# A change to a kernel

A Trainium2 kernel in raw Bass. Each change is traced through the code before it is run; then its result is given, and at the end why.

## The inputs

From the reference program:

~~~python
D_MODEL = 2048
BATCH = 1
SEQ = 256
DEPTH = 2
HEAD_DIM = 128
ATTN_WIDTH = D_MODEL // 2
N_HEADS_A = ATTN_WIDTH // HEAD_DIM
IDX_HEADS = 16
IDX_DIM = 64
INDEX_TOPK = 256
Q_BLOCK = 128
REL_BUCKETS = 32
REL_MAX_DIST = 128
CONV_CH = D_MODEL // 2
CONV_WIDTH = 31
POOL_WINDOWS = (2, 4, 8, 16)
POOL_GROUPS = len(POOL_WINDOWS)
POOL_CH = D_MODEL // POOL_GROUPS
N_GROUPS = 4
EXPERTS_PER_GROUP = 4
N_EXPERTS = N_GROUPS * EXPERTS_PER_GROUP
EXPERT_FF = D_MODEL // 4
INNER_TOPK = 2
IN_SPLITS = (ATTN_WIDTH, HEAD_DIM, HEAD_DIM, IDX_HEADS * IDX_DIM, IDX_DIM, IDX_HEADS, 2 * CONV_CH)
IN_WIDTH = sum(IN_SPLITS)
MIX_WIDTH = ATTN_WIDTH + CONV_CH
N_EVEN = (DEPTH + 1) // 2
N_ODD = DEPTH // 2
NORM_EPS = 1e-6
kernel_name = "dsa_conformer_pool_hmoe_hybrid"
_drawn_inputs = setup_inputs
def setup_inputs(seed: int = 0) -> dict:
    key = jax.random.key(seed)
    ks = jax.random.split(key, 24)
    def nrm(k, shape, scale):
        return jax.random.normal(k, shape, jnp.float32) * scale
    def gain(k, shape):
        return 1.0 + 0.05 * jax.random.normal(k, shape, jnp.float32)
    return {
        "x": nrm(ks[0], (BATCH, SEQ, D_MODEL), 1.0),
        "rel_bias": nrm(ks[1], (REL_BUCKETS, N_HEADS_A), 0.5),
        "mix_norm_e": gain(ks[2], (N_EVEN, D_MODEL)),
        "w_in_e": nrm(ks[3], (N_EVEN, D_MODEL, IN_WIDTH), D_MODEL ** -0.5),
        "q_norm_e": gain(ks[4], (N_EVEN, HEAD_DIM)),
        "k_norm_e": gain(ks[5], (N_EVEN, HEAD_DIM)),
        "conv_w_e": nrm(ks[6], (N_EVEN, CONV_WIDTH, CONV_CH), CONV_WIDTH ** -0.5),
        "conv_b_e": nrm(ks[7], (N_EVEN, CONV_CH), 0.02),
        "conv_ln_g_e": gain(ks[8], (N_EVEN, CONV_CH)),
        "conv_ln_b_e": nrm(ks[9], (N_EVEN, CONV_CH), 0.02),
        "w_out_e": nrm(ks[10], (N_EVEN, MIX_WIDTH, D_MODEL), MIX_WIDTH ** -0.5),
        "mix_norm_o": gain(ks[11], (N_ODD, D_MODEL)),
        "pool_w_o": nrm(ks[12], (N_ODD, POOL_GROUPS, POOL_CH, POOL_CH), POOL_CH ** -0.5),
        "pool_scale_o": gain(ks[13], (N_ODD, D_MODEL)),
        "ffn_norm": gain(ks[14], (DEPTH, D_MODEL)),
        "router_group_w": nrm(ks[15], (DEPTH, D_MODEL, N_GROUPS), D_MODEL ** -0.5),
        "router_group_b": nrm(ks[16], (DEPTH, N_GROUPS), 0.01),
        "router_expert_w": nrm(ks[17], (DEPTH, D_MODEL, N_EXPERTS), D_MODEL ** -0.5),
        "router_expert_b": nrm(ks[18], (DEPTH, N_EXPERTS), 0.01),
        "w_gate": nrm(ks[19], (DEPTH, N_EXPERTS, D_MODEL, EXPERT_FF), D_MODEL ** -0.5),
        "w_up": nrm(ks[20], (DEPTH, N_EXPERTS, D_MODEL, EXPERT_FF), D_MODEL ** -0.5),
        "w_down": nrm(ks[21], (DEPTH, N_EXPERTS, EXPERT_FF, D_MODEL), EXPERT_FF ** -0.5),
    }
def setup_inputs(seed=0):
    import zlib
    import numpy as np
    out = dict(_drawn_inputs(seed))
    spreads = {}
    factors = {'q_norm_e': 2.822,
     'k_norm_e': 2.755,
     'conv_ln_b_e': 3.107,
     'router_group_b': 3.613,
     'router_expert_b': 4.706}
    for name, (base, spread) in spreads.items():
        noise = np.random.default_rng([zlib.crc32(name.encode()), seed]).standard_normal(out[name].shape)
        drawn = base * np.exp(spread * noise) if base else spread * noise
        out[name] = __import__('jax').numpy.asarray(drawn.astype(out[name].dtype))
    for name, factor in factors.items():
        out[name] = (out[name] * factor).astype(out[name].dtype)
    return out
~~~

## The kernel

This version passes the check below. Parts that the changes do not touch are left out, as marked.

~~~python
from contextlib import ExitStack
import numpy as np
import concourse.bass as bass
from concourse import mybir
ALU = mybir.AluOpType
ACT = mybir.ActivationFunctionType
F32 = mybir.dt.float32
I32 = mybir.dt.int32
F32R = mybir.dt.float32r
X = mybir.AxisListType.X
P = 128
D = 2048
SEQ = 256
NT = SEQ // P
KC = D // P
# ... lines 16 to 20 left out
CC = CCH // P
PAD = TAPS - 1
WINDOWS = (2, 4, 8, 16)
NG, EPG = 4, 4
# ... lines 25 to 35 left out
GG0 = 3408
KVW = 256
IKW = 80
RING = 6
BLK = 4 * 512
HALF = BLK // 2
SPLITS = 4
ROUND = NG * EPG * 12
PASS_BLOCKS = EPG * 12
UNITS = [(0, "g"), (0, "u"), (1, "g"), (0, "d"), (1, "u"), (2, "g"), (1, "d"), (2, "u"), (3, "g"), (2, "d"),
# ... lines 46 to 51 stand in the diff
CW_ROWS = TAPS * CC
CW_HALF = CW_ROWS // 2
def mixer0_jobs():
    jobs = [("kvi", (0, 1)), ("iq0", (4, 5)), ("kT", (6,)), ("iq1", (0, 1)), ("flip", (2, 3, 4, 5))]
    jobs += [(f"il{i}", (6 + i % 2,)) for i in range(12)]
    jobs += [("a0", (2, 3)), ("g0", (4, 5)), ("q0", (0, 1)), ("q1", (2, 3))]
    jobs += [(f"qT{i}", ((6, 7, 0, 1)[i],)) for i in range(4)]
    jobs += [("lg0", (6, 7)), ("lg1", (0, 1, 2, 3)), ("a1", (4, 5)), ("g1", (6, 7))]
    jobs += [(f"pT{i}", (i % 4,)) for i in range(6)]
    jobs += [(f"oT{i}", ((2, 3, 0, 1)[i],)) for i in range(4)]
# ... lines 62 to 66 left out
BANKS = dict(JOBS)
# ... lines 68 to 73 left out
    before = [n for n, banks in JOBS[:JOB_AT[name]] if bank in banks]
# ... lines 75 to 80 left out
def build(nc, a):
    x_in, out = a["x"], a["out"]
    ctx = ExitStack()
    with ctx:
# ... lines 85 to 88 left out
        x_sb = sb("x_sb", [P, NT, D])
        xn = sb("xn", [P, NT * D])
        split_hi = sb("split_hi", [P, SPLITS, HALF], F32R)
        split_lo = sb("split_lo", [P, SPLITS, HALF], F32R)
        cat = sb("cat", [P, 4 * D], F32R)
# ... lines 94 to 107 left out
        before = const_sb[:, P:2 * P]
# ... lines 109 to 114 left out
        def cut(at, *shape):
            n = int(np.prod(shape))
            assert at + n <= WORK, (at, n)
            flat = work[:, at:at + n]
            if len(shape) == 2:
                flat = flat.rearrange("p (a b) -> p a b", b=shape[1])
            if len(shape) == 3:
                flat = flat.rearrange("p (a b c) -> p a b c", b=shape[1], c=shape[2])
            return flat, at + n
        GAIN_AT = CC * (PAD + SEQ) + CC * SEQ
        gain, _ = cut(GAIN_AT, D)
# ... lines 126 to 162 left out
            return [cat[:, at + i * a * b:at + (i + 1) * a * b].rearrange("p (a b) -> p a b", b=b) for i in range(2)]
        hT = cat_cut(0, KC, SEQ)
        convT = cat_cut(0, CC, SEQ)
        attnT = cat_cut(2 * D, HEADS, SEQ)
        dT = cat_cut(0, KC, SEQ)
        hgT = cat_cut(0, KC, P)
        actT = cat_cut(2 * D, FC, P)
        y = [cat[:, (2 + i) * D:(3 + i) * D] for i in range(2)]
        scale_bc, o2 = cut(8020, D)
# ... lines 172 to 177 stand in the diff
        pick, o3 = cut(o3, NT, P)
        comb_now, o3 = cut(o3, NT, EPG)
        comb_slot, o3 = cut(o3, EPG)
        lgt, o3 = cut(o3, NT, 20)
        oneh, o3 = cut(o3, NT, NG)
        sel1, o3 = cut(o3, NT, NG)
        sel2, o3 = cut(o3, NT, NG)
        t4a, o3 = cut(o3, NT, NG)
        t4b, o3 = cut(o3, NT, NG)
# ... lines 187 to 196 left out
        assert o3 <= GAIN_AT
# ... lines 198 to 201 left out
        npass_i = sb("npass_i", [P, 4], I32)
        ps = ctx.enter_context(nc.psum_tensor("ps", [P, 8, 512], F32))
# ... lines 204 to 216 left out
        x_stored = sem("x_stored")
# ... lines 218 to 221 left out
        x_ready = sem("x_ready")
# ... lines 223 to 272 left out
        gain_in = sem("gain_in")
        tap_made = sem("tap_made")
        diag_done = sem("diag_done")
        gained = sem("gained")
        squared = sem("squared")
        pooled_hi = sem("pooled_hi")
        pool_in = [sem(f"pool_in{s}") for s in range(NG)]
        moe = []
        for l in range(2):
            moe.append({n: sem(f"{n}_{l}") for n in (
# ... lines 283 to 289 stand in the diff
        def in_block(kq, col, n):
            return lambda slot: [(ring[:, slot, 0:4 * n].rearrange("p (k n) -> p k n", k=4),
                                  w_in[:, 4 * kq:4 * kq + 4, col:col + n])]
        def kvi_block(kq):
            def parts(slot):
                out = []
                for h in range(2):
                    rows = slice(4 * kq + 2 * h, 4 * kq + 2 * h + 2)
                    mid, end = h * HALF + 2 * KVW, h * HALF + 2 * (KVW + IKW)
                    out.append((ring[:, slot, h * HALF:mid].rearrange("p (k n) -> p k n", k=2), w_in[:, rows, K0:K0 + KVW]))
                    out.append((ring[:, slot, mid:end].rearrange("p (k n) -> p k n", k=2), w_in[:, rows, IK0:IK0 + IKW]))
# ... lines 301 to 323 left out
        def unit_done(eng, l, p, e, kind):
            eng.wait_ge(moe[l]["used"], p * (2 * PASS_BLOCKS) + (8 * (UNITS.index((e, kind)) + 1) + SPLITS))
# ... lines 326 to 346 left out
        def _(sp):
            for t in range(NT):
                sp.dma_start(x_sb[:, t, :], x_in[0, t * P:(t + 1) * P, :]).then_inc(x_loaded[t], 16)
            sp.dma_start(gain, a["mix_norm_e"].partition_broadcast(P)).then_inc(gain_in, 16)
            def small_loads():
                for dst, name in ((rel_sb, "rel_bias"), (one_hot, "one_hot")):
                    sp.dma_start(dst, a[name]).then_inc(rows_in, 16)
                row = lambda name, n: a[name][0].rearrange("(c p) -> c p", p=P)
                for at, src, n in ((V_CB, row("conv_b_e", CC), CC), (V_LG, row("conv_ln_g_e", CC), CC),
                                   (V_LB, row("conv_ln_b_e", CC), CC), (V_QN, a["q_norm_e"], 1),
                                   (V_KN, a["k_norm_e"], 1)):
                    sp.dma_start(vec_rows[at:at + n, 0, :], src).then_inc(rows_in, 16)
                taps = a["conv_w_e"][0].rearrange("w (c p) -> (w c) p", p=P)
                for h in range(2):
                    sp.dma_start(vec_rows[0:CW_HALF, 1 + h, :], taps[h * CW_HALF:(h + 1) * CW_HALF, :]).then_inc(rows_in, 16)
                for l in range(2):
                    sp.dma_start(router_w[:, l, :, 0:NG], a["router_group_w"][l].rearrange("(p k) g -> p k g", k=KC)) \
                        .then_inc(const_in, 16)
                    sp.dma_start(router_w[:, l, :, NG:20], a["router_expert_w"][l].rearrange("(p k) g -> p k g", k=KC)) \
                        .then_inc(const_in, 16)
                    sp.dma_start(router_b[:, l, 0:NG], a["router_group_b"][l:l + 1, :].partition_broadcast(P)) \
                        .then_inc(const_in, 16)
                    sp.dma_start(router_b[:, l, NG:20], a["router_expert_b"][l:l + 1, :].partition_broadcast(P)) \
                        .then_inc(const_in, 16)
            for b, parts in enumerate(mixer_blocks):
# ... lines 372 to 374 left out
                if b >= RING:
                    sp.wait_ge(mixer_lo, 2 * (b - RING + 1))
                for dst, src in parts(s):
                    sp.dma_start(dst, src).then_inc(mixer_in[s], 16)
            def load_moe(l, g, j):
                sp.dma_start(ring[:, moe_slot(l, j):moe_slot(l, j) + 1, :], moe_source(l, g, j)) \
                    .then_inc(moe[l]["in"][moe_slot(l, j)], 16)
            def stream_round(l, base):
                split = moe[l]["lo"]
                with sp.Fori(0, NG - 1) as g:
                    for j in range(RING, PASS_BLOCKS):
                        sp.wait_ge(split, g * (2 * PASS_BLOCKS) + 2 * (base + j - RING + 1))
                        if UNITS[j // 4] == (0, "d") and j % 4 == 0:
                            sp.sem_inc(down_started, 1)
                        load_moe(l, g, j)
                    for j in range(RING):
                        sp.wait_ge(split, g * (2 * PASS_BLOCKS) + 2 * (base + PASS_BLOCKS + j - RING + 1))
                        load_moe(l, g + 1, j)
                for j in range(RING, PASS_BLOCKS):
                    sp.wait_ge(split, 2 * ((NG - 1) * PASS_BLOCKS + base + j - RING + 1))
                    load_moe(l, NG - 1, j)
            for l in range(2):
                for j in range(RING):
                    owner = MOE0[l] + j - RING
                    if l == 0:
                        sp.wait_ge(mixer_lo, 2 * (owner + 1))
                    elif owner < POOL0:
                        sp.wait_ge(moe[0]["lo"], splits_more + 2 * (owner - MOE0[0] + 1))
                    else:
                        sp.wait_ge(pool_lo, 2 * (owner - POOL0 + 1))
                    load_moe(l, 0, j)
                stream_round(l, 0)
                sp.wait_ge(moe[l]["route_done"], 1)
                more = sp.value_load(npass_i[0:1, 2 * l + 1:2 * l + 2], min_val=0, max_val=NG)
                with sp.If(more > 0):
                    for j in range(RING):
                        sp.wait_ge(moe[l]["lo"], 2 * (ROUND + j - RING + 1))
                        load_moe(l, 0, j)
                    stream_round(l, ROUND)
                if l == 0:
                    splits_more = more * (2 * PASS_BLOCKS)
                    for g in range(NG):
                        sp.wait_ge(moe[0]["lo"], splits_more + 2 * (ROUND - RING + g + 1))
# ... lines 418 to 426 stand in the diff
                pool.wait_ge(sq_done, NT * (i + 1))
                nc.gpsimd.tensor_scalar(meansq[:, i], sumsq[:, i], 1.0 / D, EPS, ALU.mult, ALU.add) \
                    .then_inc(ms_done, 1)
                pool.wait_ge(ms_done, i + 1)
                nc.gpsimd.tensor_tensor(rstd[:, i], meansq[:, i], minus_half[:, 0:NT], ALU.pow) \
                    .then_inc(rstd_done, 1)
            def head_root(n, dst, tmp, src, width):
                nc.gpsimd.tensor_scalar(tmp, src, 1.0 / HD, EPS, ALU.mult, ALU.add).then_inc(head_ms, 1)
                pool.wait_ge(head_ms, n + 1)
                nc.gpsimd.tensor_tensor(dst, tmp, minus_half[:, 0:width], ALU.pow).then_inc(head_rs, 1)
# ... lines 437 to 442 left out
            def convolve(c, first, last):
# ... lines 444 to 448 left out
                for w in range(first, last):
# ... lines 450 to 455 left out
                    step(nc.gpsimd.tensor_tensor(conv[:, c, :], tap_out[:, w % 2, :], before, ALU.add))
# ... lines 457 to 460 left out
            for i in range(2):
                convolve(POOL_CHUNKS[0], 16 * i, (16, TAPS)[i])
                for t in range(NT):
                    pool.wait_ge(hsq_done, NT * i + t + 1)
                    heads = slice(4 * i, 4 * i + 4)
                    head_root(1 + NT * i + t, hrs[:, t, heads], hms[:, t, heads], hsq[:, t, heads], 4)
            convolve(POOL_CHUNKS[1], 0, TAPS)
            for n in range(SHARED_TAPS):
                c, w = SHARED_CHUNKS[n % 2], n // 2
                pool.wait_ge(tap_made, n + 1)
                if w:
                    pool.wait_ge(pool_step, steps[0] - 1)
                before = conv[:, c, :] if w else vec_sb[:, V_CB + c:V_CB + c + 1].to_broadcast([P, SEQ])
# ... lines 474 to 482 stand in the diff
                return nc.scalar.activation(out, in_, ACT.Copy, scale=scale)
            act.dma_start(const_sb[:], a["const"]).then_inc(ident_in, 16)
            def norm(i):
                if i:
                    act.wait_ge(x_ready, i)
                else:
                    act.wait_ge(x_loaded[1], 16)
                nc.scalar.activation(xn[:, D:2 * D], x_sb[:, 1, :], ACT.Square,
                                     accum_out=sumsq[:, i, 1:2]).then_inc(sq_done, 1)
# ... lines 492 to 498 left out
            def split_to(end):
                for u in range(at[0], end):
# ... lines 501 to 505 left out
                    copy(split_hi[:, u % SPLITS, 0:n], raw_half(b % RING, u % 2, n)).then_inc(mixer_hi, 1)
                at[0] = end
            def split_past(name, more):
                split_to(STREAM_END[name] + more)
            for q in range(8):
                t, kq = q // 4, q % 4
                act.wait_ge(xT_done, q + 1)
                copy(hT[0][:, 4 * kq:4 * kq + 4, t * P:(t + 1) * P],
# ... lines 514 to 516 left out
            copy(vec_sb[:, 0:V_LG], ps[:, 2, 0:V_LG])
            copy(vec_sb[:, V_LG:V_QN], ps[:, 2, V_LG:V_QN], 0.5)
            copy(vec_sb[:, V_QN:V_ROWS], ps[:, 2, V_QN:V_ROWS])
            copy(cw_sb[:], ps[:, 2, 64:64 + CW_ROWS], 0.5).then_inc(vec_out, 1)
            act.wait_ge(vec_done, 2)
            copy(bias_row, ps[0:HEADS, 3, :]).then_inc(vec_out, 1)
# ... lines 523 to 526 left out
            copy(v_sb, ps[:, 0:2, P:2 * P])
            for h in range(2):
                copy(ik2[:, :, h * ID:(h + 1) * ID], ps[:, 0:2, KVW:KVW + ID])
            copy(iw_sb, ps[:, 0:2, KVW + ID:KVW + IKW], IH ** -0.5 * ID ** -0.5).then_inc(kvi_out, 1)
# ... lines 531 to 539 left out
            copy(kT, ps[:, 6, 0:SEQ], vec_sb[:, V_KN:V_KN + 1])
            copy(ikT, ps[:, 6, SEQ:2 * SEQ]).then_inc(kT_out, 1)
            def iq_copy(i):
                wait_job(f"iq{i}")
                first = BANKS[f"iq{i}"][0]
                copy(iqT[:, 4 * i:4 * i + 4, :].rearrange("p c s -> p (c s)"),
# ... lines 546 to 550 left out
            copy(bias_sb.rearrange("p h s -> p (h s)"), ps[:, 2:6, :].rearrange("p b n -> p (b n)")).then_inc(bias_out, 1)
# ... lines 552 to 574 left out
            for i in range(4):
# ... lines 576 to 579 left out
                copy(qT[:, 4 * hq:4 * hq + 4, t * P:(t + 1) * P],
# ... lines 581 to 589 left out
            for t, lg in enumerate((logits0, bias_sb)):
                split_past("a1", 3 + 2 * t)
                act.wait_ge(prob_step, t + 1)
                for h in range(HEADS):
                    last = copy(lg[:, h, :], lg[:, h, :], srec[:, t, h:h + 1])
                last.then_inc(prob_done, 1)
            for i in range(6):
# ... lines 597 to 600 left out
                copy(dst, ps[:, BANKS[f"pT{i}"][0], :]).then_inc(pT_out, 1)
            split_past("g1", 2)
            for i in range(4):
                t, hq = i // 2, i % 2
                wait_job(f"oT{i}")
                copy(attnT[0][:, 4 * hq:4 * hq + 4, t * P:(t + 1) * P],
# ... lines 607 to 611 left out
            for n in range(SHARED_TAPS):
# ... lines 613 to 615 left out
                copy(products[n % 4], uT[:, c, w:w + SEQ], cw_sb[:, w * CC + c:w * CC + c + 1]).then_inc(tap_made, 1)
# ... lines 617 to 619 left out
            for h in range(2):
                act.wait_ge(ln_step, 2 + h)
                half = slice(4 * h, 4 * h + 4)
                nc.scalar.activation(vsq[:, half, :], conv[:, half, :], ACT.Square).then_inc(squared, 1)
            split_past("wa3", 4)
            def hi_of_conv(j):
                act.wait_ge(conv_done, j + 1)
                copy(convT[0][:, 2 * j:2 * j + 2, :], conv[:, 2 * j:2 * j + 2, :]).then_inc(conv_hi, 1)
# ... lines 628 to 641 left out
            def moe_act(l):
                m = moe[l]
                norm(1 if l == 0 else 3)
                for q in range(0, 8, 2):
                    t, kq = q // 4, q % 4
                    act.wait_ge(xT_done, 8 * (1 + l) + q + 1)
                    copy(hT32[:, 4 * kq:4 * kq + 4, t * P:(t + 1) * P], ps[:, q, :].rearrange("p (k s) -> p k s", k=4)) \
                        .then_inc(xT_out, 1)
                def split(p, first, last):
                    for u in range(first, last):
                        if u % 2 == 0:
                            act.wait_ge(m["in"][moe_slot(l, u // 2)],
                                        p * (16 * PASS_BLOCKS // RING) + 16 * (u // 2 // RING + 1))
                        act.wait_ge(m["used"], p * (2 * PASS_BLOCKS) + (u + 1))
                        copy(split_hi[:, u % SPLITS, :], raw_half(moe_slot(l, u // 2), u % 2)).then_inc(m["hi"], 1)
                split(0, 0, 4)
# ... lines 658 to 661 left out
                act.wait_ge(m["route_done"], 1)
# ... lines 663 to 666 left out
                def slots_hi(p, q):
                    act.wait_ge(m["gathered"], p * 4 + (q + 1))
                    copy(hgT[0][:, 4 * q:4 * q + 4, :], ps[:, GATHER_BANK[q], :].rearrange("p (k s) -> p k s", k=4)) \
# ... lines 670 to 672 left out
                def y_hi():
                    for b in range(4):
                        copy(y[0][:, b * 512:(b + 1) * 512], ps[:, BANK_Y + b, :]).then_inc(m["y_hi"], 1)
                def one_pass(p, first_pass=False):
                    def turned(e):
                        act.wait_ge(m["actT_done"], p * EPG + (e + 1))
                        copy(actT[0], ps[:, BANK_T, :].rearrange("p (k s) -> p k s", k=FC)).then_inc(m["actT_hi"], 1)
                    def tanh(e):
                        unit_done(act, l, p, e, "g")
                        nc.scalar.activation(th_gate[:, e % 2, :], ps[:, e % 2, :], ACT.Tanh, scale=0.5) \
                            .then_inc(m["th_gate_done"], 1)
# ... lines 684 to 698 stand in the diff
                        if e < EPG - 1:
                            split(p, gate + 12, gate + 20)
                    split(p, gate + 12, 92)
                    for q in range(3):
                        slots_hi(p + 1, q)
                    turned(EPG - 1)
                    split(p, 92, 94)
                    slots_hi(p + 1, 3)
                    split(p, 94, 96)
                more = act.value_load(npass_i[0:1, 2 * l + 1:2 * l + 2], min_val=0, max_val=NG)
                n = act.value_load(npass_i[0:1, 2 * l:2 * l + 1], min_val=NG, max_val=2 * NG)
                one_pass(0, True)
                with act.Fori(1, n) as p:
                    one_pass(p)
                unit_done(act, l, more + (NG - 1), EPG - 1, "d")
                y_hi()
            moe_act(0)
            norm(2)
            for u in range(2 * NG):
                if u == SPLITS:
                    for i in range(8):
                        act.wait_ge(dT_done, i + 1)
                        copy(dT[0][:, 2 * i:2 * i + 2, :], ps[:, i, :].rearrange("p (c s) -> p c s", c=2)).then_inc(pooled_hi, 1)
# ... lines 722 to 726 left out
                copy(split_hi[:, u % SPLITS, :], raw_half((POOL0 + u // 2) % RING, u % 2)).then_inc(pool_hi, 1)
            moe_act(1)
        @block.vector
        def _(dve):
# ... lines 731 to 739 left out
            def norm(i, permuted):
                if i:
                    dve.wait_ge(x_ready, i)
                else:
                    dve.wait_ge(x_loaded[0], 16)
                stt(out=xn[:, 0:D], in0=x_sb[:, 0, :], scalar=1.0, in1=x_sb[:, 0, :], op0=ALU.mult, op1=ALU.mult,
# ... lines 746 to 751 left out
                for t in range(NT):
                    dst, src, by = xn[:, t * D:(t + 1) * D], x_sb[:, t, :], gain
# ... lines 754 to 757 left out
            def low(dst, full, hi):
                return tt(dst, full, hi.bitcast(F32), ALU.subtract)
            def split_channels():
                for q in range(8):
                    t, kq = q // 4, q % 4
                    at = (slice(None), slice(4 * kq, 4 * kq + 4), slice(t * P, (t + 1) * P))
# ... lines 764 to 776 left out
            def convolve(first, last):
                for n in range(first, last):
                    c, w = conv_ops[n]
                    tap = cw_sb[:, w * CC + c:w * CC + c + 1]
                    if w == 0:
                        ts(conv[:, c, :], uT[:, c, 0:SEQ], tap, vec_sb[:, V_CB + c:V_CB + c + 1], ALU.mult, ALU.add) \
                            .then_inc(conv_step, 1)
                    else:
                        dve.wait_ge(conv_step, n - 1)
                        stt(out=conv[:, c, :], in0=uT[:, c, w:w + SEQ], scalar=tap, in1=conv[:, c, :],
                            op0=ALU.mult, op1=ALU.add).then_inc(conv_step, 1)
            at = [0, 0]
            taps_open = [DVE_TAPS // 2]
            def split_to(end, taps=0):
                for u in range(at[0], end):
# ... lines 792 to 795 left out
                    more = min(taps, taps_open[0] - at[1])
                    convolve(at[1], at[1] + more)
                    at[1] += more
                at[0] = end
            def split_past(name, more, taps=0):
                split_to(STREAM_END[name] + more, taps)
            def gated_input(i):
# ... lines 803 to 805 left out
                stt(out=uT[:, 4 * i:4 * i + 4, PAD:PAD + SEQ], in0=th_glu, scalar=1.0,
                    in1=ps[:, first:first + 2, :].rearrange("p b (c s) -> p (b c) s", s=SEQ),
                    op0=ALU.add, op1=ALU.mult).then_inc(u_done, 1)
                dve.wait_ge(u_done, i + 1)
            def normalise_q(i):
                for t in range(NT):
                    dve.wait_ge(qsq_done, NT * i + t + 1)
                    nc.vector.tensor_reduce(hsq[:, t, 4 * i:4 * i + 4],
                                            qn[:, t, 512 * i:512 * i + 512].rearrange("p (h d) -> p h d", h=4),
                                            X, ALU.add).then_inc(hsq_done, 1)
# ... lines 816 to 831 left out
            for i in range(12):
# ... lines 833 to 836 left out
                for m, h in enumerate(heads):
# ... lines 838 to 840 left out
                    last = stt(out=score[:, t, 0:S], in0=il_relu[:, i % 2, m * S:(m + 1) * S], scalar=iw_sb[:, t, h:h + 1],
                               in1=causal[:, SEQ - S:SEQ] if start else score[:, t, 0:S], op0=ALU.mult, op1=ALU.add)
# ... lines 843 to 866 left out
            for t in range(NT):
                S = (t + 1) * P
                stt(out=picked[:, t, 0:S], in0=picked[:, t, 0:S], scalar=NEG, in1=causal[:, SEQ - S:SEQ],
                    op0=ALU.add, op1=ALU.add).then_inc(topk_step, 1)
            split_past("q0", 1)
            dve.wait_ge(topk_step, n + 4)
            for t, (dst, src) in enumerate(((logits0, bias_sb[:, :, P:SEQ]), (bias_sb, bias_sb))):
                S = (t + 1) * P
                tt(dst, src, picked[:, t, 0:S].unsqueeze(1).to_broadcast([P, HEADS, S]), ALU.add).then_inc(logit_step, 1)
# ... lines 876 to 884 left out
            for t, (flat, lg) in enumerate(((flat0, logits0), (flat1, bias_sb))):
                wait_job(f"lg{t}")
                first, end = BANKS[f"lg{t}"][0], BANKS[f"lg{t}"][-1] + 1
                src = ps[:, first:end, :].rearrange("p b n -> p (b n)")
                stt(out=flat, in0=src, scalar=HD ** -0.5, in1=flat, op0=ALU.mult, op1=ALU.add).then_inc(logit_step, 1)
# ... lines 890 to 899 left out
            for i in range(4):
                t, hq = i // 2, i % 2
                part = (slice(None), slice(4 * hq, 4 * hq + 4), slice(t * P, (t + 1) * P))
# ... lines 903 to 909 left out
            def add_x(n, t, bank):
                cols = x_sb[:, t, n * 512:(n + 1) * 512]
                tt(cols, ps[:, bank, :], cols, ALU.add).then_inc(x_added, 1)
# ... lines 913 to 929 left out
            ts(rvar, ps[:, BANKS["var"][0], 0:NT], 1.0 / CCH, EPS, ALU.mult, ALU.add).then_inc(ln_step, 1)
# ... lines 931 to 940 left out
            def silu(j):
                dve.wait_ge(th_conv_done, j + 1)
                two = conv[:, 2 * j:2 * j + 2, :]
                stt(out=two, in0=th_conv[:, 2 * j:2 * j + 2, :], scalar=1.0, in1=two, op0=ALU.add, op1=ALU.mult) \
                    .then_inc(conv_done, 1)
            def lo_of_conv(j):
                dve.wait_ge(conv_hi, j + 1)
                two = slice(2 * j, 2 * j + 2)
# ... lines 949 to 967 left out
            tick_off().then_inc(x_ready, 1)
            dve.wait_ge(const_in, 16 * 8)
            def moe_dve(l):
                m = moe[l]
                norm(1 if l == 0 else 3, True)
                turned_channels(1 + l)
                def split(p, first, last):
                    for u in range(first, last):
                        dve.wait_ge(m["hi"], p * (2 * PASS_BLOCKS) + (u + 1))
                        low(split_lo[:, u % SPLITS, :], raw_half(moe_slot(l, u // 2), u % 2), split_hi[:, u % SPLITS, :]) \
                            .then_inc(m["lo"], 1)
                split(0, 0, 4)
# ... lines 980 to 993 left out
                chain(tt(lgt, src, router_b[:, l, :].unsqueeze(1).to_broadcast([P, NT, 20]), ALU.add))
# ... lines 995 to 999 left out
                chain(nc.vector.tensor_reduce(col(1), ex_g, X, ALU.add))
# ... lines 1001 to 1006 left out
                chain(nc.vector.tensor_reduce(el, prod.rearrange("p t (g e) -> p t e g", g=NG), X, ALU.add))
                first_max(sel1, el, col(3))
                chain(stt(out=t4b, in0=sel1, scalar=NEG, in1=el, op0=ALU.mult, op1=ALU.add))
# ... lines 1010 to 1012 left out
                chain(tt(sel1, sel1, sel2, ALU.add))
                dve.wait_ge(m["exp_out"], 2)
                chain(tt(wgt, ex_e, sel1, ALU.mult))
                chain(nc.vector.tensor_reduce(col(5), wgt, X, ALU.add))
# ... lines 1017 to 1027 left out
                chain(stt(out=rank_in[:, :, 0:NG], in0=rank, scalar=1.0, in1=oneh, op0=ALU.add, op1=ALU.mult))
                chain(ts(rank_in[:, :, NG:2 * NG], rank_in[:, :, 0:NG], -1.0 - P, None, ALU.add))
                chain(ts(rank_in[:, :, 0:NG], rank_in[:, :, 0:NG], -1.0, None, ALU.add))
# ... lines 1031 to 1033 left out
                chain(nc.vector.tensor_copy(npass_i[:, 2 * l + 1:2 * l + 2], cnt[:, 1:2]))
                chain(ts(cnt[:, 2:3], cnt[:, 1:2], float(NG), None, ALU.add))
                chain(nc.vector.tensor_copy(npass_i[:, 2 * l:2 * l + 1], cnt[:, 2:3]))
                tick_off().then_inc(m["x_moved"], 1)
                tick_off().then_inc(m["route_done"], 1)
# ... lines 1039 to 1043 left out
                def slots_lo(p, q):
                    dve.wait_ge(m["slots_hi"], p * 4 + (q + 1))
                    part = (slice(None), slice(4 * q, 4 * q + 4))
                    low(hgT[1][part], ps[:, GATHER_BANK[q], :].rearrange("p (k s) -> p k s", k=4), hgT[0][part]) \
                        .then_inc(m["gather_out"], 1)
                def y_lo(p, b):
                    dve.wait_ge(m["y_hi"], p * 4 + (b + 1))
                    cols = slice(b * 512, (b + 1) * 512)
                    low(y[1][:, cols], ps[:, BANK_Y + b, :], y[0][:, cols]).then_inc(m["y_lo"], 1)
                def add_y(p, i):
                    t, b = i // 4, i % 4
                    dve.wait_ge(m["scattered"], p * 8 + (i + 1))
                    cols = x_sb[:, t, b * 512:(b + 1) * 512]
                    tt(cols, ps[:, BANK_Y + b, :], cols, ALU.add).then_inc(m["x_moved"], 1)
# ... lines 1058 to 1060 left out
                def one_pass(p, first_pass=False):
                    def gate(e):
                        dve.wait_ge(m["th_gate_done"], p * EPG + (e + 1))
                        stt(out=gated[:, e % 2, :], in0=th_gate[:, e % 2, :], scalar=1.0, in1=ps[:, e % 2, :],
                            op0=ALU.add, op1=ALU.mult).then_inc(m["gated_done"], 1)
                    def times_up(e):
                        dve.wait_ge(m["gated_done"], p * EPG + (e + 1))
                        dve.wait_ge(m["misc_out"], p + 1)
                        unit_done(dve, l, p, e, "u")
                        by_j = lambda t: t.rearrange("p (j k) -> p j k", k=FC)
                        stt(out=act.rearrange("p (k j) -> p j k", k=FC), in0=by_j(gated[:, e % 2, :]),
                            scalar=comb_slot[:, e:e + 1], in1=by_j(ps[:, 2, :]), op0=ALU.mult, op1=ALU.mult) \
                            .then_inc(m["act_done"], 1)
                    def turned_lo(e):
                        dve.wait_ge(m["actT_hi"], p * EPG + (e + 1))
                        low(actT[1], ps[:, BANK_T, :].rearrange("p (k s) -> p k s", k=FC), actT[0]).then_inc(m["actT_out"], 1)
# ... lines 1077 to 1087 stand in the diff
                    split(p, 16, 20)
                    times_up(0)
                    for e in range(1, EPG):
                        at = 8 * UNITS.index((e, "g"))
                        split(p, at + 4, at + 10)
                        turned_lo(e - 1)
                        split(p, at + 10, at + 12)
                        if e == 1:
                            dve.wait_ge(m["misc_done"], p + 1)
                            pick_tokens(p + 1)
                        split(p, at + 12, at + 13)
                        gate(e)
                        if e < EPG - 1:
                            split(p, at + 13, at + 28)
                            times_up(e)
                    split(p, at + 13, 92)
                    times_up(EPG - 1)
                    for q in range(3):
                        slots_lo(p + 1, q)
                    turned_lo(EPG - 1)
                    split(p, 92, 94)
                    slots_lo(p + 1, 3)
                    split(p, 94, 96)
                more = dve.value_load(npass_i[0:1, 2 * l + 1:2 * l + 2], min_val=0, max_val=NG)
                n = dve.value_load(npass_i[0:1, 2 * l:2 * l + 1], min_val=NG, max_val=2 * NG)
                one_pass(0, True)
                with dve.Fori(1, n) as p:
# ... lines 1115 to 1120 stand in the diff
                tick_off().then_inc(x_ready, 1)
            moe_dve(0)
            norm(2, False)
            dve.wait_ge(scale_in, 32)
            def pool_split(u):
                dve.wait_ge(pool_hi, u + 1)
                low(split_lo[:, u % SPLITS, :], raw_half((POOL0 + u // 2) % RING, u % 2), split_hi[:, u % SPLITS, :]) \
                    .then_inc(pool_lo, 1)
            for u in range(SPLITS):
                pool_split(u)
# ... lines 1131 to 1134 left out
            for i in range(8):
# ... lines 1136 to 1143 left out
                cols = x_sb[:, t, g * 512:(g + 1) * 512]
                tt(cols, mixed[:, i % 2, :], cols, ALU.add).then_inc(mix_step, 1)
            dve.wait_ge(mix_step, 16)
            tick_off().then_inc(x_ready, 1)
            moe_dve(1)
        @block.tensor
        def _(pe):
# ... lines 1151 to 1162 left out
            def turn_x(i, n):
                for q in range(8):
# ... lines 1165 to 1167 left out
                    for k in range(4 * kq, 4 * kq + 4):
                        last = turn(ps[:, q, (k % 4) * P:(k % 4 + 1) * P], xn[:, t * D + k * P:t * D + (k + 1) * P])
# ... lines 1170 to 1181 left out
            def pick_parts(parts, *index):
                return [part[index] for part in parts]
            ALL = slice(None)
# ... lines 1185 to 1192 left out
            def channels_job(name, between=lambda q: None):
                start_job(name)
                for q in range(8):
                    between(q)
                    w = next_unit(2, 512)
                    for k in range(2):
                        first, end = q == 0 and k == 0, q == 7 and k == 1
                        for c in range(4):
                            last = product(ps[:, BANKS[name][c // 2], (c % 2) * SEQ:(c % 2 + 1) * SEQ],
                                           pick_parts(w, ALL, k, slice(c * P, (c + 1) * P)), pick_parts(hT, ALL, 2 * q + k),
                                           first and c % 2 == 0, end, skip_group_check=True)
                    last.then_inc(mixer_used, 1)
            def tokens_job(name, between=lambda q: None):
                start_job(name)
                for q in range(8):
                    between(q)
                    w = next_unit(2, 512)
                    for k in range(2):
                        for t, b in enumerate(BANKS[name]):
                            last = product(ps[:, b, :], pick_parts(hT, ALL, 2 * q + k, slice(t * P, (t + 1) * P)),
                                           pick_parts(w, ALL, k), q == 0 and k == 0, q == 7 and k == 1)
                    last.then_inc(mixer_used, 1)
            def kvi_job():
                start_job("kvi")
                for q in range(8):
# ... lines 1218 to 1221 left out
                    for k in range(2):
                        first, end = q == 0 and k == 0, q == 7 and k == 1
                        for t in range(NT):
                            h = pick_parts(hT, ALL, 2 * q + k, slice(t * P, (t + 1) * P))
                            product(ps[:, t, 0:KVW], h, pick_parts(kv, ALL, k), first, end, skip_group_check=True)
                            last = product(ps[:, t, KVW:KVW + IKW], h, pick_parts(ki, ALL, k), False, end,
                                           skip_group_check=True)
                    last.then_inc(mixer_used, 1)
            def out_job(name, parts, between=lambda q: None):
                start_job(name)
                for q in range(4):
                    between(q)
                    w = next_unit(2, 512)
                    for k in range(2):
                        for t, b in enumerate(BANKS[name]):
                            last = product(ps[:, b, :], pick_parts(parts, ALL, 2 * q + k, slice(t * P, (t + 1) * P)),
# ... lines 1238 to 1255 left out
            def indexer(i):
# ... lines 1257 to 1259 left out
                for m, h in enumerate(heads):
                    rows = slice((h % 2) * ID, (h % 2 + 1) * ID)
# ... lines 1262 to 1376 left out
            def moe_pe(l):
                m = moe[l]
                pe.sem_inc(m["used"], SPLITS)
# ... lines 1380 to 1391 left out
                def gather(p, quads=range(4)):
                    pe.wait_ge(m["pick_ready"], p + 1)
                    for q in quads:
                        if q >= 2:
                            pe.wait_ge(m["gather_out"], p * 4 + (q - 1))
                        for k in range(4 * q, 4 * q + 4):
                            for t in range(NT):
                                last = mm(ps[:, GATHER_BANK[q], (k % 4) * P:(k % 4 + 1) * P],
                                          xn[:, t * D + k * P:t * D + (k + 1) * P], pick[:, t, :],
                                          start=(t == 0), stop=(t == NT - 1))
# ... lines 1402 to 1413 stand in the diff
                    last.then_inc(m["scattered"], 1)
                def one_pass(p, first_pass=False):
                    unit_no = [0]
                    def weights(k, n):
                        u = unit_no[0]
                        unit_no[0] += 1
                        pe.wait_ge(m["lo"], p * (2 * PASS_BLOCKS) + (u + 1))
                        return unit(u % SPLITS, k, n)
                    def project(bank, between=lambda q: None):
                        for q in range(8):
                            w = weights(2, 512)
                            for k in range(2):
                                last = product(ps[:, bank, :], pick_parts(hgT, ALL, 2 * q + k), pick_parts(w, ALL, k),
                                               q == 0 and k == 0, q == 7 and k == 1)
                            last.then_inc(m["used"], 1)
                            between(q)
                    def turn_act(e):
                        pe.wait_ge(m["act_done"], p * EPG + (e + 1))
                        if e == 0:
                            pe.wait_ge(m["misc_out"], p + 1)
                        for k in range(FC):
                            last = turn(ps[:, BANK_T, k * P:(k + 1) * P], act[:, k * P:(k + 1) * P])
# ... lines 1436 to 1443 stand in the diff
                                for n in range(2):
                                    last = product(ps[:, BANK_Y + 2 * half + n, :], pick_parts(actT, ALL, k),
                                                   pick_parts(w, ALL, n), e == 0 and k == 0, e == EPG - 1 and k == FC - 1)
# ... lines 1447 to 1456 stand in the diff
                                last = mm(ps[:, BANK_T, SEQ:SEQ + EPG], pick[:, t, :], comb_now[:, t, :],
                                          start=(t == 0), stop=(t == NT - 1))
                            last.then_inc(m["misc_done"], 1)
                    for e, kind in UNITS:
                        if kind == "g":
                            project(e % 2, (lambda q: turn_act(e - 1) if q == 5 else None) if e else beside_first)
                        elif kind == "u":
                            project(BANK_U, (lambda q: None) if e else (lambda q: beside_first(8 + q)))
                            if e == EPG - 1:
                                gather(p + 1, range(3))
                                turn_act(e)
                                gather(p + 1, range(3, 4))
                        else:
                            down(e)
                more = pe.value_load(npass_i[0:1, 2 * l + 1:2 * l + 2], min_val=0, max_val=NG)
                n = pe.value_load(npass_i[0:1, 2 * l:2 * l + 1], min_val=NG, max_val=2 * NG)
                one_pass(0, True)
# ... lines 1474 to 1480 stand in the diff
            for c in range(KC):
                bank, off, g = c // 2, (c % 2) * SEQ, c // 4
                mm(ps[:, bank, off:off + SEQ], xn[:, c * P:(c + 1) * P], band[:, 0, g * SEQ:(g + 1) * SEQ],
                   start=True, stop=False)
                last = mm(ps[:, bank, off + P:off + SEQ], xn[:, D + c * P:D + (c + 1) * P],
                          band[:, 1, g * SEQ + P:(g + 1) * SEQ], start=False, stop=True)
                if c % 2:
                    last.then_inc(dT_done, 1)
            for g in range(NG):
# ... lines 1490 to 1492 left out
                for t in range(NT):
                    for h in range(2):
                        w = unit((2 * g + h) % SPLITS, 2, 512)
                        for k in range(2):
                            last = product(ps[:, 2 * g + t, :], pick_parts(dT, ALL, 4 * g + 2 * h + k, slice(t * P, (t + 1) * P)),
# ... lines 1498 to 1502 left out
    before = (i[:, None] < i[None, :]).astype(np.float32)
# ... lines 1504 to 1521 left out
def kernel(**inputs):
# ... lines 1523 to 1529 left out
    aps["out"] = nc.dram_tensor("out_0", (1, SEQ, D), F32, kind="ExternalOutput").ap()
# ... lines 1531 to 1533 left out
~~~

## The check

Each version is built for the chip and then run in the instruction-level simulator with its race detector on. The run must end, and the outputs must be finite and agree with the reference within bounds. A version can fail by a data race, a semaphore race, a deadlock, NaN or inf, wrong values, a read of memory that it has not written, or a refusal by the build. The simulator fills memory that was never written with NaN and refuses most reads of bytes that still belong to an earlier tile. The race detector takes semaphore waits and drains, with what follows from them, as order. Queue order serves between TensorE's matmuls and transposes, except in the row-tile case below; on another engine it does not order a compute instruction's write after an earlier compute instruction's read, whatever the distance. It also counts as data races, when nothing orders them, two engines on one PSUM bank and 32-partition quadrant, reads included; two matmuls from different row tiles of one tiling mode into one bank and quadrant; and two Pool instructions in which different Q7 cores both read or both write the same 16 partitions, the cores being counted from each operand's start partition. A wait on an engine's compute instruction covers its earlier compute instructions. Most reads of SBUF or PSUM bytes last written under another tensor's name are refused, padding included.

## Change 1, to the kernel above

~~~diff
--- before.py
+++ after.py
@@ -46,6 +46,7 @@
          (3, "u"), (3, "d")]
 BANK_U, BANK_T, BANK_Y = 2, 3, 4
 GATHER_BANK = (0, 1, 0, 1)
+SCATTER_AT = (1, 3, 5, 7, 9, 11, 13, 14)
 NPASS = 2 * NG + 1
 V_CB, V_LG, V_LB, V_QN, V_KN = 0, CC, 2 * CC, 3 * CC, 3 * CC + 1
 V_ROWS = 3 * CC + 2
@@ -172,6 +173,9 @@
         band, o2 = cut(o2, NT, 4 * SEQ)
         mixed, o2 = cut(o2, 2, 512)
         hT32, _ = cut(8020, KC, SEQ)
+        STAGES = 3
+        stage, end = cut(GAIN_AT + D, STAGES, 512)
+        assert end <= 8020
         th_gate, o3 = cut(0, 2, 512)
         gated, o3 = cut(o3, 2, 512)
         act, o3 = cut(o3, 512)
@@ -283,7 +287,7 @@
                 "router_done", "route_step", "exp_out", "exp_in", "rank_done", "route_done", "pick_ready", "gathered", "gather_out",
                 "rank_in", "misc_done", "misc_out", "th_gate_done", "gated_done", "act_done",
                 "actT_done", "actT_out", "slots_hi",
-                "actT_hi", "y_hi", "y_lo", "scattered", "x_moved", "hi", "lo", "used")})
+                "actT_hi", "staged", "y_hi", "y_lo", "scattered", "x_moved", "hi", "lo", "used")})
             moe[l]["in"] = [sem(f"moe_in{l}_{s}") for s in range(RING)]
         w_in = a["w_in_e"][0].rearrange("(p k) n -> p k n", k=KC)
         w_out = a["w_out_e"][0].rearrange("(c p) n -> p c n", p=P)
@@ -418,9 +422,13 @@
                         sp.dma_start(ring[:, (POOL0 + g) % RING, :].rearrange("p (k n) -> p k n", k=4),
                                      a["pool_w_o"][0, g].rearrange("(k p) n -> p k n", p=P)) \
                             .then_inc(pool_in[g], 16)
-            sp.wait_ge(x_ready, 4)
-            sp.dma_start(out[0].rearrange("(t p) d -> p t d", p=P), x_sb[:]).then_inc(x_stored, 16)
-            sp.wait_ge(x_stored, 16)
+                else:
+                    for i in range(8):
+                        t, b = i // 4, i % 4
+                        sp.wait_ge(moe[1]["x_moved"], more * 8 + (8 * (NG - 1) + i + 2))
+                        cols = slice(b * 512, (b + 1) * 512)
+                        sp.dma_start(out[0, t * P:(t + 1) * P, cols], x_sb[:, t, cols]).then_inc(x_stored, 16)
+            sp.wait_ge(x_stored, 16 * 8)
         @block.gpsimd
         def _(pool):
             def root(i):
@@ -474,9 +482,21 @@
                 step(nc.gpsimd.tensor_tensor(conv[:, c, :], products[n % 4], before, ALU.add))
             pool.wait_ge(ln_step, 4)
             nc.gpsimd.tensor_tensor(rstd_conv, rvar, minus_half[:, 0:NT], ALU.pow).then_inc(ln_pool, 1)
+            def add_passes(l):
+                m = moe[l]
+                pool.wait_ge(m["route_done"], 1)
+                n = pool.value_load(npass_i[0:1, 2 * l:2 * l + 1], min_val=NG, max_val=2 * NG)
+                with pool.Fori(1, n) as p:
+                    for i in range(8):
+                        t, b = i // 4, i % 4
+                        pool.wait_ge(m["staged"], (p - 1) * 8 + (i + 1))
+                        cols = x_sb[:, t, b * 512:(b + 1) * 512]
+                        nc.gpsimd.tensor_tensor(cols, stage[:, i % STAGES, :], cols, ALU.add).then_inc(m["x_moved"], 1)
             root(1)
+            add_passes(0)
             root(2)
             root(3)
+            add_passes(1)
         @block.scalar
         def _(act):
             def copy(out, in_, scale=1.0):
@@ -684,15 +704,24 @@
                     if not first_pass:
                         split(p, 0, 4)
                         y_hi()
-                    split(p, 4, 11)
-                    tanh(0)
-                    split(p, 11, 16)
+                    for u in range(4, 19):
+                        split(p, u, u + 1)
+                        if not first_pass and u - 2 in SCATTER_AT:
+                            i = SCATTER_AT.index(u - 2)
+                            act.wait_ge(m["scattered"], (p - 1) * 8 + (i + 1))
+                            if i == 0:
+                                act.wait_ge(m["x_moved"], (p - 1) * 8 + 1)
+                            if i >= STAGES:
+                                act.wait_ge(m["x_moved"], (p - 1) * 8 + (i - STAGES + 2))
+                            copy(stage[:, i % STAGES, :], ps[:, BANK_Y + i % 4, :]).then_inc(m["staged"], 1)
+                        if u == 10:
+                            tanh(0)
                     act.wait_ge(m["misc_done"], p + 1)
                     copy(pickT[:], ps[:, BANK_T, 0:NT * P].rearrange("p (t s) -> p t s", t=NT))
                     copy(comb_slot, ps[:, BANK_T, NT * P:NT * P + EPG]).then_inc(m["misc_out"], 1)
                     for e in range(1, EPG):
                         gate = 8 * UNITS.index((e, "g"))
-                        split(p, 16 if e == 1 else gate - 4, gate + 10)
+                        split(p, 19 if e == 1 else gate - 4, gate + 10)
                         turned(e - 1)
                         split(p, gate + 10, gate + 12)
                         tanh(e)
@@ -1077,11 +1106,8 @@
                     if not first_pass:
                         split(p, 0, 4)
                     for i in range(12):
-                        if not first_pass:
-                            if i < 4:
-                                y_lo(p - 1, i)
-                            else:
-                                add_y(p - 1, i - 4)
+                        if not first_pass and i % 2 == 0 and i < 8:
+                            y_lo(p - 1, i // 2)
                         split(p, 4 + i, 5 + i)
                         if i == 8:
                             gate(0)
@@ -1115,6 +1141,7 @@
                     one_pass(p)
                 for b in range(4):
                     y_lo(more + (NG - 1), b)
+                dve.wait_ge(m["x_moved"], more * 8 + (8 * (NG - 1) + 1))
                 for i in range(8):
                     add_y(more + (NG - 1), i)
                 dve.wait_ge(m["x_moved"], n * 8 + 1)
@@ -1402,12 +1429,14 @@
                         last.then_inc(m["gathered"], 1)
                 pe.wait_ge(m["route_done"], 1)
                 gather(0)
-                def scatter(p, i):
+                def scatter(p, i, last_pass=False):
                     t, b = i // 4, i % 4
                     if t == 0:
                         pe.wait_ge(m["y_lo"], p * 4 + (b + 1))
+                    elif last_pass:
+                        pe.wait_ge(m["x_moved"], p * 8 + (b + 2))
                     else:
-                        pe.wait_ge(m["x_moved"], p * 8 + (b + 2))
+                        pe.wait_ge(m["staged"], p * 8 + (b + 1))
                     for part in range(2):
                         last = mm(ps[:, BANK_Y + b, :], pickT[:, t, :], y[part][:, b * 512:(b + 1) * 512],
                                   start=part == 0, stop=part == 1)
@@ -1436,8 +1465,8 @@
                         last.then_inc(m["actT_done"], 1)
                     def down(e):
                         pe.wait_ge(m["actT_out"], p * EPG + (e + 1))
-                        if e == 0:
-                            pe.wait_ge(m["x_moved"], p * 8 + 1)
+                        if e == 0 and not first_pass:
+                            pe.wait_ge(m["staged"], p * 8)
                         for k in range(FC):
                             for half in range(2):
                                 w = weights(2, 512)
@@ -1447,10 +1476,9 @@
                                 last.then_inc(m["used"], 1)
                     pe.wait_ge(m["gather_out"], p * 4 + 4)
                     def beside_first(u):
-                        i = u - 1 if u < 5 else u - 4
-                        if not first_pass and (1 <= u < 5 or 8 <= u < 12):
-                            scatter(p - 1, i)
-                        if u == 12:
+                        if not first_pass and u in SCATTER_AT:
+                            scatter(p - 1, SCATTER_AT.index(u))
+                        if u == 15:
                             for t in range(NT):
                                 turn(ps[:, BANK_T, t * P:(t + 1) * P], pick[:, t, :])
                             for t in range(NT):
@@ -1474,7 +1502,7 @@
                 with pe.Fori(1, n) as p:
                     one_pass(p)
                 for i in range(8):
-                    scatter(more + (NG - 1), i)
+                    scatter(more + (NG - 1), i, True)
             moe_pe(0)
             pe.wait_ge(xn_done, NT * 3)
             pe.wait_ge(scale_in, 32)
~~~

### Trace

1. The hunks, in order.
 - `SCATTER_AT` = (1,3,5,7,9,11,13,14): PE unit after which scatter i runs.
 - `stage`: three [P,512] slots cut from `work` behind `gain`.
 - A `staged` semaphore per layer.
 - SP: eight output DMAs, gated on `moe[1]["x_moved"]`, replace one gated on `x_ready`.
 - Pool: `add_passes(l)` adds `stage` into `x_sb` and increments `x_moved`.
 - ACT: units 4 to 18 are split singly; `ps[:, BANK_Y + i % 4, :]` is copied to `stage`, incrementing `staged`; the e=1 split now starts at 19.
 - DVE: in-loop `add_y` is removed, `y_lo` goes before even i below 8, and a wait precedes the final adds.
 - PE: scatter and `down(0)` wait on `staged`; the misc turn moves to u=15; the final scatters pass `True`.

2. Space. CC = 8 and PAD = 30, so GAIN_AT = 8*286 + 2048 = 4336. `stage` begins at 4336 + 2048 = 6384 and ends at 6384 + 1536 = 7920, below 8020, so the new assert holds. `hT32` and `scale_bc` start at 8020 and `o3` ends by 4336. Earlier users of 6384 to 7920 stand in left-out lines. The total semaphore count cannot be formed either.

3. Operand legality. Pool reads `stage` and `x_sb`, both SBUF. ACT performs the PSUM read, which the Trainium skill's PSUM page allows to ScalarE and denies to GpSimd. The copy is fp32 to fp32. Nothing is refused here.

4. `x_moved` arithmetic. DVE's tick makes it 1 before `route_done`. Pool loops p = 1..n-1 with n = NG + more, giving 1 + 8(n-1). DVE's added wait is more*8 + 8*3 + 1, the same number, so Pool's increments all precede DVE's. SP's wait for i is that value plus i+1, which is the i-th final add. With the intended number of increments these agree.

5. Is `down(0)` safe on the first pass, with its wait on `x_moved` gone? PE runs `pe.wait_ge(m["route_done"], 1)` before `gather(0)`, and the tick for `route_done` follows the one for `x_moved` on DVE. The removed wait is thus covered.

6. DVE lost its in-loop waits on `scattered`. Can `y_lo` overwrite `y[1]` under an earlier scatter? `y_lo` waits on `y_hi`, which ACT issues after its own waits on `scattered` in the previous pass, up to i=7. The order passes through ACT. `pickT` is rewritten only after `misc_done`, whose matmuls come at u=15, behind scatter 7 at u=14 on PE.

7. The ACT loop by hand in pass p=1: `for u in range(4, 19)` with `u - 2 in SCATTER_AT`.
 - u=4: u-2=2, not in the tuple.
 - u=5: 3, so i=1; waits `scattered` >= 2, copies bank 5 to slot 1, `staged` = 1.
 - u=7: 5, i=2, slot 2, `staged` = 2.
 - u=9: 7, i=3, slot 0, `staged` = 3.
 - u=11: 9, i=4; u=13: 11, i=5; u=15: 13, i=6; u=16: 14, i=7.
 - u=17 and u=18: 15 and 16, neither in the tuple.

 i=0 needs u-2 = 1, that is u=3. Units 0 to 3 are split by `split(p, 0, 4)` ahead of the loop, with no stage copy. Hence `if i == 0:` never holds, scatter 0 is never copied, and a pass makes seven `staged` increments, not eight.

8. Does another instruction supply the eighth? The only printed increment of `staged` is in that copy. PE's `sem_inc` goes to `used`. The left-out ACT lines predate the semaphore, so none can increment it.

9. Do the waits of pass 1 get as far as needing it?
 - Scatter 4 waits `staged` >= 1, met by copy i=1. Scatters 5, 6 and 7 need 2, 3 and 4, met by copies 2, 3 and 4.
 - Copy i=3 waits `x_moved` >= 2, which Pool's add 0 supplies once `staged` >= 1. Copies 4 to 7 need 3 to 6, from adds 1 to 4, which need `staged` 2 to 5. Copies through i=5 give 5 before copy 7 needs it. No earlier stop.
 - Unit supply: `hi` of u=5 needs unit 1 done, and PE increments `used` before `between`. `y_lo(0, 3)` precedes DVE's split 10, while copy i=3 waits after ACT's split 9, so DVE is not held there.
 - PE finishes units 0 to 15 and the misc turn, then g1, the third entry of `UNITS`, then reaches `down(0)`.

10. There PE meets `if e == 0 and not first_pass: pe.wait_ge(m["staged"], p * 8)`, which asks for 8 at p=1. `staged` stands at 7. ACT can make no copy until pass 2; its remaining splits need `used` from the down units that PE has not run, so it stops within four units. DVE then lacks `hi`. Pool's add 7 also waits `staged` >= 8. No engine can advance.

11. Is pass 1 certain? `n` is loaded with min NG = 4, and `Fori(1, n)` runs at p = 1, 2, 3 for any routing. The stop falls in layer 0.

12. Could something fail earlier? Pool's add 0 starts once copy i=1 makes `staged` = 1 and reads slot 0, which no stage copy has written; slot 0 is first written by copy i=3, after add 0. So there is no race there, but add 0 reads whatever `work` held at 6384 to 6895. If no mixer stage wrote those bytes, they are NaN and the failure would be a read of unwritten memory. The deciding lines are left out. Adds 1 to 6 read slots whose copies precede their waits.

13. Weighing. The missing eighth increment stops PE at `down(0)` of pass 1 on every schedule. The read of slot 0 comes earlier but fails only if those bytes were never written, which the printed lines do not show. Wrong sums would not be seen, because the run would not end. The forecast is a deadlock.

Verdict before the run: it deadlocks (chance of passing: 2 in 100).

### Result

The version deadlocked.

~~~text
DeadlockException: Deadlock detected!
simulate(): machine quiescent with 8 timeline(s) still parked — deadlock:
  Core 0: PE waits for ACT, ACT waits for PE.
  The program has branches, so an instruction said to be still to come may never run.
  Core 0: PE is stuck at I-10918 (RegisterAlu, just before kernel.py:1206): staged_0 (Sem198) is 7 and must be >= 8. ACT I-3356 (Activation, kernel.py:503) adds 1 on each pass of its loop, and ACT is stuck in that loop at I-3508; 6 more instructions would add to it.
  Core 0: ACT is stuck at I-3508 (Activation, kernel.py:503): used_0 (Sem205) is 124 and must be >= 125. PE I-10645 (Matmult, kernel.py:1208) adds 1 on each pass of its loop, and PE is stuck in that loop at I-10918; 95 more instructions would add to it.
  Core 0: DVE is stuck at I-6067 (TensorTensor, kernel.py:788): hi_0 (Sem203) is 124 and must be >= 125. ACT I-3322 (Activation, kernel.py:503) adds 1 on each pass of its loop, and ACT is stuck in that loop at I-3508; 95 more instructions would add to it.
  Core 0: SP is stuck at I-13765 (FusedRegOps, just before kernel.py:384): lo_0 (Sem204) is 124 and must be >= 126. DVE I-5897 (TensorTensor, kernel.py:788) adds 1 on each pass of its loop, and DVE is stuck in that loop at I-6067; 95 more instructions would add to it.
  Core 0: PL is stuck at I-2363 (TensorTensor, kernel.py:494): staged_0 (Sem198) is 7 and must be >= 8. ACT I-3356 (Activation, kernel.py:503) adds 1 on each pass of 
~~~

## Trying a fix

Steps 7 and 10 found it: `staged_0` is 7 and must be >= 8 for PE and Pool because copy 0 needs `u` = 3. Testing `u - 3` supplies all eight copies, at `u` = 4 to 17, after `y_hi()`; an earlier loop start would precede it.

~~~diff
--- before.py
+++ after.py
@@ -707,6 +707,6 @@
                     for u in range(4, 19):
                         split(p, u, u + 1)
-                        if not first_pass and u - 2 in SCATTER_AT:
-                            i = SCATTER_AT.index(u - 2)
+                        if not first_pass and u - 3 in SCATTER_AT:
+                            i = SCATTER_AT.index(u - 3)
                             act.wait_ge(m["scattered"], (p - 1) * 8 + (i + 1))
                             if i == 0:
~~~

Copies now fall at `u` = 4, 6, 8, 10, 12, 14, 16 and 17, so `staged` gains eight per pass. Each awaited scatter follows PE unit `u - 3`, already split by ACT; copy 3 still precedes `tanh(0)`. Copy 0 now makes its `x_moved` wait, ordering slot and `x_sb` reuse between passes. The risk is a fault in later passes, the final adds or layer 1, none of which ran before. The counts there agree, so passing is likely. Chance of passing: 85 in 100.

The patched version passed the check.

The run confirms that eight copies per pass meet the waits on `staged` in both layers, and the sums agree. The patch cures the fault in the simulator (it was not run on a chip). Copies 1 to 7 each come one ACT split later. Changing the first `SCATTER_AT` entry to 2 is another place, untested. As for "an earlier loop start would precede it": `range(3, 19)` alone would still follow `y_hi()`, but split unit 3 twice.

## Why change 1 failed

The deciding rule is in the code: a wait may not ask for more increments than can come before it. Before the change, `down(0)` waited on `x_moved`, fed by `add_y` calls that a plain index placed in the DVE loop, so no table entry could be missed. A chip would hang too (not run); the Trainium skill's debugging page lists an unsatisfiable set of semaphore waits as a cause of hangs.

The trace in hindsight. The forecast was right, and by the real cause. Step 7 decided it; steps 8 to 10 showed no other supplier, no earlier stop, and PE held at `down(0)`. "Stops within four units" in step 10 holds: units 24 to 27 pass, and unit 28 needs a unit that PE has not run.

Step 12 rested on left-out lines for the bytes of slot 0. The failing run settles that doubt: a seventh copy requires copy 3, which waits for Pool's add 0, so add 0 ran and its read was not refused. That second fault, adding a slot not yet staged, is absent from the patched version, where copy 0 fills slot 0 first. The semaphore total in step 2 was also left open; the build accepted it.

To carry over. When instructions that feed a semaphore are placed in a loop by looking up an index in a table, list the loop's range against every table entry, the first and the last included, and compare the number of increments with the waits that need them.
